# A change to a kernel

A Trainium2 kernel in raw Bass. Each change is traced through the code before it is run; then its result is given, and at the end why.

## The inputs

From the reference program:

~~~python
D_MODEL = 1024
BATCH = 1
SEQ = 512
DEPTH = 2
CTX_LEN = 256
GRID_W = 64
EPS = 1e-6
A_WIDTH = D_MODEL // 4
A_HEADS = 4
A_HEAD_DIM = A_WIDTH // A_HEADS
CHUNK = 128
B_WIDTH = D_MODEL // 2
B_HEADS = 4
B_V_DIM = B_WIDTH // B_HEADS
B_QK_DIM = B_V_DIM // 2
ROPE_AXIS_DIM = B_QK_DIM // 2
ROPE_THETA = 10000.0
Q_BLOCK = 128
C_WIDTH = D_MODEL // 4
C_CONV = 31
MIX_WIDTH = A_WIDTH + B_WIDTH + C_WIDTH
QK_COLS = B_HEADS * 2 * B_QK_DIM
COL_A = 0
COL_Q = COL_A + 2 * A_WIDTH
COL_K = COL_Q + QK_COLS
COL_V = COL_K + QK_COLS
COL_C = COL_V + B_WIDTH
IN_COLS = COL_C + 2 * C_WIDTH
D_FF = ((8 * D_MODEL // 3 + 127) // 128) * 128
FFN_CONV = 3
F32 = jnp.float32
HEAD_DIM = 64
A_HEADS_2 = 8
A_KV_HEADS = 2
A_GROUP = A_HEADS_2 // A_KV_HEADS
B_HEADS_2 = 8
NA_ROWS = 8
NA_COLS = 16
MLA_HEADS = 16
MLA_Q_LORA = 768
MLA_KV_LORA = 256
MLA_NOPE_DIM = 64
MLA_ROPE_DIM = 32
MLA_V_DIM = 64
D_FF_2 = 2816
CONV_WIDTH = 3
N_MOD = 6
DEEPNORM_ALPHA = (2 * DEPTH) ** 0.25
def setup_inputs(seed=0):
    out = dict(first_inputs(seed))
    for name, value in second_inputs(seed + 1).items():
        if name != "x":
            out[name + "_2"] = value
    return out
def setup_inputs(seed=0):
    import zlib
    import numpy as np
    out = dict(_drawn_inputs(seed))
    spreads = {}
    factors = {'ln_v_g': 3.447,
     'ln_v_b': 7.989,
     'b_s': 7.976,
     'q_norm_g': 6.572,
     'k_norm_g': 6.123,
     'subln_g': 2.703,
     'conv_b': 8.0,
     'ln_c_g': 4.355,
     'ln_c_b': 8.0,
     'ffn_conv_b': 5.193,
     'ctx_2': 8.0,
     'c_ctx_2': 4.069,
     'l0_q_gain_2': 8.0,
     'l0_k_gain_2': 8.0,
     'l0_rpb_2': 6.536,
     'l0_ln1_b_2': 2.817,
     'l0_conv_b_2': 8.0,
     'l0_ln2_b_2': 2.819,
     'l1_cq_gain_2': 8.0,
     'l1_ckv_gain_2': 8.0,
     'l1_w_uq_2': 5.805,
     'l1_ln1_b_2': 2.945,
     'l1_conv_b_2': 36.073,
     'l1_ln2_b_2': 2.876}
    for name, (base, spread) in spreads.items():
        noise = np.random.default_rng([zlib.crc32(name.encode()), seed]).standard_normal(out[name].shape)
        drawn = base * np.exp(spread * noise) if base else spread * noise
        out[name] = __import__('jax').numpy.asarray(drawn.astype(out[name].dtype))
    for name, factor in factors.items():
        out[name] = (out[name] * factor).astype(out[name].dtype)
    return out
~~~

## The kernel

This version passes the check below. Parts that the changes do not touch are left out, as marked.

~~~python
import math
from contextlib import ExitStack, contextmanager
import numpy as np
import concourse.bass as bass
from concourse import mybir
ALU = mybir.AluOpType
ACT = mybir.ActivationFunctionType
AX = mybir.AxisListType
F32 = mybir.dt.float32
F32R = mybir.dt.float32r
P = 128
D = 1024
DC = D // P
LAT, CTX = 512, 256
TOK = LAT + CTX
NTC = TOK // P
# ... lines 17 to 43 left out
    row, col = (pos // GRID_W).astype(np.float32), (pos % GRID_W).astype(np.float32)
# ... lines 45 to 71 left out
        self.res, self.add, self.square, self.log, self.root, self.sums = res, add, square, log, root, sums
def spans(toks):
    return [(0, LAT), (LAT, CTX)] if toks == TOK else [(0, toks)]
def build(nc, d, out):
# ... lines 76 to 133 left out
                                   Seam([(0, 256), (256, 256)], (0, 1), 2, {1: (0, -1)}, {1: (0, 1)}, {1: (0, 0)}, {1: (0, 3)}, {1: (0, 4)},
                                        {1: (0, 2)}))
            if blk == 0 and l == 0:
                L["ffn"][1][1].seam = Seam([(0, 256), (256, 256), (LAT, CTX)], (0, 2, 1), 2, {1: (0, 5), 2: (0, -1)}, {1: (0, 6), 2: (1, 3)},
                                           {1: (0, 5), 2: (1, 1)}, {1: (0, 7), 2: (1, 5)}, {1: (0, 7), 2: (1, 6)}, {1: (0, 6), 2: (1, 5)})
            layers.append(L)
    n_tiles = sum(x.n for x in lin)
    lin_of = [x for x in lin for _ in range(x.n)]
    kc_of = [x.kc for x in lin for _ in range(x.n)]
    pieces_of = [c if isinstance(c, list) else [(c, P)] for x in lin for c in x.cols]
    ahead_tiles = {x.t0 + 1 for x in lin if x.ahead}
    third_tiles = {x.t0 + 2 for x in lin if x.name == "w_out" and x.lead}
    weight_slot = []
    for t in range(n_tiles):
        weight_slot.append(2 if t in ahead_tiles or t in third_tiles else (t + sum(a < t for a in ahead_tiles)) % 2)
    slot_user = [max((u for u in range(t) if weight_slot[u] == weight_slot[t]), default=None) if weight_slot[t] < 2 else None for t in range(n_tiles)]
    slabs_of = [sum(len(pieces_of[k]) for k in range(t % 2, t + 1, 2)) for t in range(n_tiles)]
    ctx = ExitStack()
    with ctx:
        base = nc.sbuf_base
        arena = ctx.enter_context(nc.sbuf_tensor("arena", [P, (nc.sbuf_usable_end - base - 64) // 4], F32))
        at = [(base + 31) // 32 * 32]
        def place(name, shape, dt=F32, offset=None):
            nbytes = 4 * int(np.prod(shape[1:]))
            if offset is None:
# ... lines 159 to 166 stand in the diff
        HL = place("HL", [P, DC, TOK], F32R)
        big0 = at[0]
        BIG = place("BIG", [P, 22 * TOK])
        big = lambda c: BIG[:, c * TOK:(c + 1) * TOK]
        MH = place("MH", [P, HFF, TOK], F32R, big0)
        ML = place("ML", [P, HFF, TOK], F32R, big0 + HFF * TOK * 4)
        CQH = place("CQH", [P, 6, LAT], F32R, big0)
        CQL = place("CQL", [P, 6, LAT], F32R, big0 + 6 * LAT * 4)
        CKH = place("CKH", [P, 2, TOK], F32R, big0 + 12 * LAT * 4)
        CKL = place("CKL", [P, 2, TOK], F32R, big0 + 12 * LAT * 4 + 2 * TOK * 4)
        RAW = [place(f"RAW{i}", [P, KMAX, P]) for i in range(2)]
        SPH = [place(f"SPH{i}", [P, KMAX, P], F32R) for i in range(2)]
        SPL = [place(f"SPL{i}", [P, KMAX, P], F32R) for i in range(2)]
        pt0 = at[0]
        PT = place("PT", [P, NTC, LAT])
        vt0 = at[0]
        VT = place("VT", [P, NTC, 512])
        TMP = [place(f"TMP{i}", [P, TOK]) for i in range(3)]
        CST = place("CST", [P, CONST_COLS])
        PCOL = place("PCOL", [P, 2, P])
        MODS = [place(f"MOD{i}", [P, 2, 48]) for i in range(2)]
        MUL = place("MUL", [P, 2, 2, DC])
        SC = place("SC", [P, DC, 4])
        SCP = place("SCP", [P, DC, 32])
        SM = place("SM", [P, 40])
# ... lines 192 to 221 left out
        CACC = place("CACC", [P, 2, CONVW], F32, e0)
        WSN = place("WSN", [P, 4, P], F32, e0 + 6272 + 512 * 7)
        WST = place("WST", [P, 4, P], F32, e0 + 6272 + 512)
        BST = place("BST", [P, 2, P], F32, e0 + 6272 + 512 * 5)
        assert 8 * CONVW <= 6272 and 6272 + 512 * 11 <= 4 * TOK * 4
        BIAS = [[place(f"BIAS{r}{i}", [P, 4 * NEAR], F32, at0 + i * 16 * NEAR) for i in range(2)]
                for r, at0 in enumerate((e0, big0 + 2 * TOK * 4))]
        PTR = place("PTR", [P, 2 * NTC, LAT], F32, pt0)
        VRAW = place("VRAW", [P, 4, TOK], F32, vt0)
        VTB = place("VTB", [P, NTC, 512], F32, big0 + 14 * TOK * 4)
        HHF = place("HHF", [P, DC, TOK], F32, hh0)
        HLF = place("HLF", [P, DC, TOK], F32, hh0 + DC * TOK * 4)
        VTG = place("VTG", [P, NTC, P], F32, e0 + 32 * NEAR)
        KSW = TMP[2]
        r0 = big0 + 12 * LAT * 4 + 4 * TOK * 4
        RCQ = place("RCQ", [P, 6, LAT], F32, pt0)
        RTB = place("RTB", [P, 2, LAT], F32, vt0)
        RCK = place("RCK", [P, 2, TOK], F32, vt0 + 8 * LAT + 512)
        QR = [place(f"QR{i}", [P, LAT], F32, r0 + i * LAT * 4) for i in range(4)]
        KR = place("KR", [P, TOK], F32, r0 + 4 * LAT * 4)
        QN = [place(f"QN{i}", [P, LAT], F32, r0 + 4 * LAT * 4 + TOK * 4 + i * LAT * 4) for i in range(2)]
        KN = [place(f"KN{i}", [P, TOK], F32, r0 + 6 * LAT * 4 + (1 + i) * TOK * 4) for i in range(2)]
        EXR = [place(f"EXR{i}", [P, TOK], F32, r0 + 6 * LAT * 4 + (3 + i) * TOK * 4) for i in range(3)]
        VV = HHF[:, 0:3, LAT:TOK]
# ... lines 246 to 252 stand in the diff
        def sem(name):
            return ctx.enter_context(nc.semaphore(name))
        class S:
            hi_ready = sem("hi_ready")
            lo_ready = sem("lo_ready")
            tile_done = sem("tile_done")
            tile_free = sem("tile_free")
            part_done = sem("part_done")
            part_free = sem("part_free")
            const_landed = sem("const_landed")
            ws_landed = sem("ws_landed")
            bst_landed = sem("bst_landed")
            rope_landed = sem("rope_landed")
            swap_landed = sem("swap_landed")
            bias_filled = sem("bias_filled")
            bias_made = sem("bias_made")
            pe_step = sem("pe_step")
            act_step = sem("act_step")
            dve_step = sem("dve_step")
            pool_step = sem("pool_step")
            in_copied = sem("in_copied")
            par_turned = sem("par_turned")
            par_copied = sem("par_copied")
            c_ready = sem("c_ready")
# ... lines 277 to 293 left out
            rs_ready = sem("rs_ready")
            rs_done = sem("rs_done")
            rs_free = sem("rs_free")
            mean_in = sem("mean_in")
            mean_done = sem("mean_done")
            centered = sem("centered")
            h_mid = sem("h_mid")
            h_hi = sem("h_hi")
            h_ready = sem("h_ready")
            alpha_done = sem("alpha_done")
            gains_ready = sem("gains_ready")
            token_var = sem("token_var")
            inverse_ready = sem("inverse_ready")
            sq_single = sem("sq_single")
            squares_in = sem("squares_in")
            token_squares = sem("token_squares")
            shift_squared = sem("shift_squared")
            shift_copied = sem("shift_copied")
            shifted = sem("shifted")
            var_ready = sem("var_ready")
            x_done = sem("x_done")
            turned = sem("turned")
            turn_free = sem("turn_free")
            qk_ready = sem("qk_ready")
            mix_in = sem("mix_in")
# ... lines 319 to 324 stand in the diff
            pt_ready = sem("pt_ready")
            pt_dve = sem("pt_dve")
            r_pool = sem("r_pool")
            pool_weighed = sem("pool_weighed")
            dve_weighed = sem("dve_weighed")
            qrp_landed = [sem("qrp_landed0"), sem("qrp_landed1")]
            sub_in = sem("sub_in")
            rope_free = sem("rope_free")
            sig_done = sem("sig_done")
            ffn_conv = sem("ffn_conv")
            ffn_tap = sem("ffn_tap")
            ffn_silu = sem("ffn_silu")
            ffn_mid = sem("ffn_mid")
            ffn_hi = sem("ffn_hi")
            ffn_lo = sem("ffn_lo")
            lam_in = sem("lam_in")
            lam_done = sem("lam_done")
            lam_exp = sem("lam_exp")
            kv_in = sem("kv_in")
            cq_ready = sem("cq_ready")
            bias_free = sem("bias_free")
            hd_ready = sem("hd_ready")
            out_turned = sem("out_turned")
            out_copied_dve = sem("out_copied_dve")
            out_copied_act = sem("out_copied_act")
# ... lines 350 to 378 left out
        block = ctx.enter_context(nc.Block())
        def positive(value):
            return not isinstance(value, int) or value > 0
        class Walk:
            def __init__(self, eng):
                self.eng = eng
                self.made, self.taken = {}, {}
# ... lines 386 to 389 left out
            def one(self, sem, at=None):
                if at is None:
                    self.made[sem] = self.made.get(sem, 0) + 1
                    at = self.made[sem]
                self.last = (sem, at)
                return 1
# ... lines 396 to 541 left out
        def attention_groups(L):
# ... lines 543 to 546 left out
            def add_group(kind, seq, **k):
                q0, nq, j0, nj = seq
                groups.append(dict(q0=q0, nq=nq, j0=j0, nj=nj, kind=kind, **k))
            if blk == 0:
                slots = [18, 19, 20, 21, "T0", "T1", 2, 3]
                for h in range(4):
                    for seq in seqs:
                        add_group("diff", seq, slots=slots, maps=[(big(4 + h), big(8 + h), r) for r in halves],
                                  v=[lambda j, h=h: VT[:, j, h * P:(h + 1) * P]], rows=[slice(0, P)], dst=4 + h)
            elif l == 0:
                slots = ["T0", "T1", 5, "H4", "H5", "H6"]
                for p in range(4):
                    for seq in seqs:
                        add_group("plain", seq, slots=slots, maps=[(big(p), big(4) if p // 2 == e else KSW, halves[e]) for e in range(2)],
                                  v=[lambda j, p=p: VTG[:, j, 64 * (p // 2):64 * (p // 2) + 64]] * 2, rows=halves, dst=p)
                for p in range(4):
                    for seq in seqs:
                        add_group("plain" if seq[0] else "near", seq if seq[0] else (0, LAT, 0, 4), pair=p,
                                  slots=[0, 1] + ([5 + p, 9 + p] if p else ["H7", "L7"]) + ["T0", "T1", "T2", 5],
                                  maps=[(big(6 + p), big(10 + p), halves[e]) for e in range(2)],
                                  v=[lambda j, c=64 * (2 * p + e): VTB[:, j, c:c + 64] for e in range(2)], rows=halves, dst=4 + p)
            else:
                slots = ["T0", "T1", "T2", "E0", "E1", "E2"]
                for p in range(8):
                    add_group("mla", seqs[0], slots=slots, pair=p, rows=halves, dst=p,
                              v=[lambda j, p=p, e=e: VTP[p % 2][:, j // 2, P * (j % 2) + 64 * e:P * (j % 2) + 64 * e + 64] for e in range(2)])
            return groups
        before = dict(steps=0, rounds=0, act=0, dve=0, halves=0, pool=0, weighed=0)
        read = [(0, 0), (0, 0)]
        class Attention:
# ... lines 577 to 582 stand in the diff
                    self.steps += [(G, [u]) for u in range(NTC - 2)] if G["nq"] == LAT else [(G, [0, 1])]
                self.n = len(self.steps) + self.lag + 1
                self.late = L.get("late")
                self.pieces = {} if self.mla else {-1: (0,), 0: (1,), 1: (2, 3)} if self.diff else {-1: (0,), 0: (1, 2, 3)}
                self.evac_at = max(self.pieces, default=None)
                self.mix_at = {2: 0, 3: 1, 4: 6, 5: 7} if self.diff else {}
                self.tiles = {}
                if self.mla:
                    for n in range(len(self.steps)):
                        if n % 4 > 0 and n // 4 < 7:
                            self.tiles[n] = L["heads"][n // 4 + 1][n % 4 - 1]
                count = dict(rounds=before["rounds"], act=before["act"], dve=before["dve"])
                self.turned, self.copied = {}, {}
                self.by_pool, self.by_dve = [], []
                pool_n, dve_n = before["pool"], before["weighed"]
                for G, _ in self.steps:
                    pool_n += 2 if G["kind"] == "near" else 1
                    dve_n += 0 if G["kind"] == "near" else 1
                    self.by_pool.append(pool_n)
                    self.by_dve.append(dve_n)
                before.update(pool=pool_n, weighed=dve_n)
                def new(kind, act, dve, **k):
                    r = dict(kind=kind, n=count["rounds"], act=act, dve=dve, bank_act=read[-2][0], bank_dve=read[-2][1], **k)
                    count["rounds"] += 1
                    count["act"] += act
# ... lines 608 to 611 left out
                def turn_v(p):
                    return [new("v", True, False, pair=p, j0=j0, nj=nj) for j0, nj in ((0, 4), (4, 2))]
                self.first = turn_v(0) if self.mla else []
                self.rounds = []
                turned = 1
                for n in range(self.n):
                    m, c = n - self.lag, n - self.lag - 1
                    rr = []
                    if 0 <= m < len(self.steps):
                        G, blocks = self.steps[m]
                        chunks = [(e, j, b) for e in range(len(G["v"])) for j in range(G["nj"]) for b in range(len(blocks))]
                        size = 3 if len(chunks) == 6 else 4
                        parts = [chunks[k:k + size] for k in range(0, len(chunks), size)]
                        for k, part in enumerate(parts):
                            on_dve = not self.diff and (k == (1 if self.mla else 0) or k == 2 and m % 2 == 0)
                            rr.append(("p", not on_dve, on_dve, dict(step=m, chunks=part)))
                    out = 0 <= c < len(self.steps) and self.closes(c)
                    if self.diff and n > self.lag and not out and turned < 4:
                        rr += [("v", True, False, dict(pair=turned, j0=j0, nj=nj)) for j0, nj in ((0, 4), (4, 2))]
                        turned += 1
                    if out:
                        rr.insert(2 if self.mla else len(rr), ("o", True, not self.diff, dict(step=c)))
# ... lines 634 to 641 left out
                    if self.mla and 0 < n < len(self.steps) and n % 4 == 0:
# ... lines 643 to 648 left out
            def side(self, n, e):
                return 2 * (self.base["steps"] + n) + e
            def sides_end(self):
                return self.side(len(self.steps), 0)
            def step(self, n):
                return self.base["steps"] + n
            def weighed_by_pool(self, n, e):
                return e == 0 or self.steps[n][0]["kind"] == "near"
            def slot(self, n, e):
                slots = self.steps[n][0]["slots"]
                return SLOTS[slots[(2 * n + e) % len(slots)]]
            def slot_turned(self, n, e):
                m = n - len(self.steps[n][0]["slots"]) // 2
                return self.turned[m, e] if m >= 0 else 0
            def half_of(self, n):
                return self.base["halves"] + sum(self.closes(m) for m in range(n))
            def ring_cols(self, n):
                blocks = self.steps[n][1]
                at = 256 * (self.half_of(n) % 2) + P * (blocks[0] % 2)
                return slice(at, at + P * len(blocks))
            def out_parts(self, n, x, c):
                G, blocks = self.steps[n]
                if G["kind"] == "near":
                    return [(slice(P * (u % 2), P * (u % 2) + P), grid_block(x[:, c, 0:LAT], u)) for u in (blocks[-1] - 1, blocks[-1])]
                return [(slice(0, 256), x[:, c, self.out_cols(n)])]
            def out_cols(self, n):
# ... lines 675 to 684 stand in the diff
            def probs(self, n, e, b=0):
                G, blocks = self.steps[n]
                nk = G["nj"] * P
                ex = self.slot(n, e)
                if self.mla:
                    return ex[:, 0:nk].rearrange("p (h k) -> p h k", h=2)
                return ex[:, b * nk:(b + 1) * nk]
        def top_col(n, e, b=0, k=1):
            at = 4 * (n % 2) + 2 * e + b
            return ATT[:, at:at + k]
        def sum_col(n, e, b=0, k=1):
            at = 8 + 4 * (n % 2) + 2 * e + b
            return ATT[:, at:at + k]
        def inverse_col(n, e, b=0, k=1):
            at = 16 + 4 * (n % 4) + 2 * e + b
            return ATT[:, at:at + k]
        for L in layers:
            L["attention"] = Attention(L)
        def strips(r):
            out = []
            for e in range(2):
                k = [i for i, c in enumerate(r["chunks"]) if c[0] == e]
                if k:
                    out.append((e, sorted({r["chunks"][i][1] for i in k}), k[0]))
# ... lines 709 to 722 left out
        def _(sp):
# ... lines 724 to 768 left out
            def load_biases(A):
# ... lines 770 to 772 left out
                sp.wait_ge(S.s_done, A.side(near[0], 1) + 1)
# ... lines 774 to 808 left out
        def _(pool):
# ... lines 810 to 830 left out
            def attention(A):
                if A.mla:
# ... lines 833 to 835 left out
                for n, (G, blocks) in enumerate(A.steps):
                    nk = G["nj"] * P
                    for e in range(2):
                        if A.weighed_by_pool(n, e):
                            pool.wait_ge(S.r_pool, A.by_pool[n] - (1 if G["kind"] == "near" and e == 0 else 0))
                            for b in range(len(blocks)):
                                ex = A.slot(n, e)[:, b * nk:(b + 1) * nk]
                                last = pool.tensor_scalar(ex, ex, inverse_col(n, e, b), None, ALU.mult)
                            last.then_inc(S.pool_weighed, 1)
                    if A.mla and n % 4 == 1 and 1 <= n // 4 < 7:
                        p = n // 4 + 1
                        pool.wait_ge(S.hd_ready, p // 2 + 1)
                        pool.wait_ge(S.s_done, A.side(4 * (p - 1), 0))
# ... lines 849 to 851 left out
            stage_tokens(d["ctx"][0], CTX // P, LAT // P)
# ... lines 853 to 925 left out
        def _(pe):
# ... lines 927 to 937 left out
            def keep_clock(n, bank):
                for _ in range(n):
                    mm(bank[:, 0:P], IDENT, IDENT, True, True)
# ... lines 941 to 1090 left out
            def mixer_job(li, L, job):
# ... lines 1092 to 1122 left out
                elif kind == "turn":
                    use_stat(li, job)
                    if name[0] == "G":
                        c, nj = 2 + int(name[1]), T // P
                        pe.wait_ge(S.gmlp_ready, 2 * li + int(name[1]) + 1)
                    else:
                        c, nj = 12, NTC
                        pe.wait_ge(S.tile_free, L["w_in"].t0 + L["order"].index(c) + 1)
                    for j in range(nj):
# ... lines 1132 to 1142 left out
            def turn_tokens(j0, n, first):
                pe.wait_ge(S.x_landed[j0 > 0], 16 * first)
                rs_read()
                for j in range(j0, j0 + n):
                    if before := w.seen(S.in_copied, 1, 2):
                        pe.wait_ge(S.in_copied, before)
                    ps = (STAT, AUX)[j % 2]
                    for c in range(DC):
                        last = pe.transpose(ps[:, c * P:(c + 1) * P], XSTG[:, j * D + c * P:j * D + (c + 1) * P], IDENT)
# ... lines 1152 to 1158 left out
            def norm_parts(toks, center, chunk, full=True, summed=False):
                def statistics(n, grp):
# ... lines 1161 to 1181 left out
                    w.made[S.sq_used] = w.made.get(S.sq_used, 0) + len(squares)
# ... lines 1183 to 1194 left out
            def norm(groups, toks, center, chunk, full=True, summed=False):
                rs_read()
                statistics, broadcast = norm_parts(toks, center, chunk, full, summed)
                n0 = w.made.get(S.rs_done, 0)
# ... lines 1199 to 1231 left out
            def turn_chunks(batches):
                rs_read()
                for b in batches:
                    if before := w.seen(S.turn_free, 1, 2):
                        pe.wait_ge(S.turn_free, before)
                    ps = (STAT, AUX)[turns[0] % 2]
                    turns[0] += 1
                    for k, (src, n, rows) in enumerate(b):
                        last = pe.transpose(ps[:, k * n:(k + 1) * n], src, IDENT[rows, rows])
# ... lines 1241 to 1244 left out
            def attention(A, L):
# ... lines 1246 to 1250 left out
                def turn(r):
                    bank_free(r)
                    bank = turn_bank(r)
                    if r["kind"] == "p":
                        m = r["step"]
                        nk = A.steps[m][0]["nj"] * P
                        sides = {e for e, _, _ in r["chunks"]}
                        if A.diff:
                            pe.wait_ge(S.dve_weighed, A.by_dve[m])
                        elif A.steps[m][0]["kind"] == "near":
                            pe.wait_ge(S.pool_weighed, A.by_pool[m] - (0 if 1 in sides else 1))
                        else:
                            if 0 in sides:
                                pe.wait_ge(S.pool_weighed, A.by_pool[m])
                            if 1 in sides:
                                pe.wait_ge(S.dve_weighed, A.by_dve[m])
                        for k, (e, j, b) in enumerate(r["chunks"]):
                            at = b * nk + j * P
                            last = pe.transpose(bank[:, k * P:(k + 1) * P], A.slot(m, e)[:, at:at + P], IDENT)
                    else:
                        pe.wait_ge(S.tile_free, (L["heads"][r["pair"]][2] if A.mla else A.late).t0 + 1)
                        for k in range(r["nj"]):
                            j = r["j0"] + k
                            v = VV[:, j // 2, P * (j % 2):P * (j % 2) + P] if A.mla else big(12 + r["pair"])[:, j * P:(j + 1) * P]
                            last = pe.transpose(bank[:, k * P:(k + 1) * P], v, IDENT)
                    last.then_inc(S.t_done, 1)
                def scores(n, part):
# ... lines 1278 to 1298 stand in the diff
                            if part == 1:
                                last.then_inc(S.s_done, 1)
                        return
                    p, u = G["pair"], blocks[0]
                    if part == 0 and u == 0:
                        pe.wait_ge(S.qrp_landed[p % 2], 32 * (p // 2 + 1))
                        pe.wait_ge(S.tile_free, max(x.t0 for x in L["heads"][p][:2]) + 1)
                    for half in range(2):
                        keys = slice(384 * half, 384 * half + 384)
                        for e in range(2):
                            o = A.scores(n, e)[:, half, :]
                            if part == 0:
                                rows = slice(64 * e, 64 * e + 64)
                                mm(o, QN[p % 2][rows, u * P:(u + 1) * P], KN[p % 2][rows, keys], True, False)
                            else:
                                g = 2 * half + e
                                rows = slice(32 * g, 32 * g + 32)
                                last = mm(o, QRP[p % 2][rows, u // 2, P * (u % 2):P * (u % 2) + P], KR[rows, keys], False, True)
                                if half:
                                    last.then_inc(S.s_done, 1)
                def values(r):
                    G, blocks = A.steps[r["step"]]
                    bank_free(r)
                    pe.wait_ge(S.pt_ready, A.copied[r["step"]][0])
                    pe.wait_ge(S.pt_dve, A.copied[r["step"]][1])
                    at = 256 * (A.half_of(r["step"]) % 2)
                    if G["kind"] == "near":
# ... lines 1326 to 1328 left out
                        for u in (blocks[-1] - 1, blocks[-1]):
                            a = P * (u % 2)
                            for j in range(2):
                                for e, rows in enumerate(G["rows"]):
                                    last = mm(turn_bank(r)[rows, a:a + P], G["v"][e](near_values(u, j)), PTR[:, NTC * e + j, at + a:at + a + P],
                                              False, j == 1 and u == blocks[-1])
                        last.then_inc(S.t_done, 1)
                        return
                    for j in range(G["nj"]):
                        for e, rows in enumerate(G["rows"]):
                            last = mm(turn_bank(r)[rows, 0:256], G["v"][e](G["j0"] + j), PTR[:, NTC * e + j, at:at + 256],
                                      j == 0, j == G["nj"] - 1)
# ... lines 1341 to 1344 left out
                if A.mla:
# ... lines 1346 to 1354 left out
                for n in range(A.n):
# ... lines 1356 to 1368 left out
                    if A.mla:
                        for r in rr[2:]:
                            step(r)
                    if n < 3:
                        keep_clock(((13, 0, 0) if A.mla else (0, 0, 7) if A.diff else (0, 8, 0))[n], STAT if A.mla else AUX)
# ... lines 1374 to 1376 left out
                    if not A.mla:
                        for r in rr[2:]:
                            step(r)
                pe.wait_ge(S.exp_done, A.sides_end())
# ... lines 1381 to 1393 left out
            for li, L in enumerate(layers):
# ... lines 1395 to 1472 left out
                if blk == 0:
# ... lines 1474 to 1479 left out
                    m0 = w.made.get(S.rs_done, 0)
# ... lines 1481 to 1491 left out
                else:
                    key_sums, key_spread = norm_parts(TOK, False, lambda c: RCK[:, c, :])
                    query_sums, query_spread = norm_parts(LAT, False, lambda c: RCQ[:, c, :])
                    n0 = w.made.get(S.rs_done, 0)
# ... lines 1496 to 1556 left out
        def _(act):
# ... lines 1558 to 1604 left out
            def column_root(toks, dim, full):
                e, cols, std = norm_cols(w.made.get(S.std_ready, 0), toks, full)
# ... lines 1607 to 1612 left out
            def square_single(src, toks):
                if before := w.seen(S.sq_used, 1, 2):
                    act.wait_ge(S.sq_used, before)
                slot = w.made.get(S.sq_ready, 0) % 2
# ... lines 1617 to 1653 left out
            def rms_seam(x, shift):
# ... lines 1655 to 1669 left out
                def root(n):
                    a, m = seam.parts[n]
                    act.wait_ge(S.act_step, w.made[S.act_step])
# ... lines 1673 to 1751 left out
            def read_turns(dsts, n):
                for dst, cnt in dsts:
                    act.wait_ge(S.turned, w.seen(S.turned))
                    ps = (STAT, AUX)[turns[0] % 2]
                    turns[0] += 1
                    act.wait_ge(*w.last)
                    act.activation(dst, ps[:, 0:cnt * n].rearrange("p (j n) -> p j n", n=n), ACT.Copy)\
                        .then_inc(S.turn_free, w.one(S.turn_free))
            def attention(A, L, begin=None, mixed=None):
                def read_turn(r):
                    act.wait_ge(S.t_done, r["n"] + 1)
                    bank = turn_bank(r)
                    if r["kind"] == "p":
                        m = r["step"]
                        at = A.ring_cols(m)
                        size = at.stop - at.start
                        for e, js, k in strips(r):
                            src = bank[:, k * P:k * P + len(js) * size].rearrange("p (j n) -> p j n", n=size)
                            last = act.activation(PTR[:, NTC * e + js[0]:NTC * e + js[-1] + 1, at], src, ACT.Copy)
                    elif r["kind"] == "v":
                        p, j0, nj = r["pair"], r["j0"], r["nj"]
                        if A.diff:
                            last = act.activation(VT[:, j0:j0 + nj, p * P:(p + 1) * P], bank[:, 0:nj * P].rearrange("p (j n) -> p j n", n=P), ACT.Copy)
                        else:
                            last = act.activation(VTP[p % 2][:, j0 // 2:(j0 + nj) // 2, :],
                                                  bank[:, 0:nj * P].rearrange("p (a n) -> p a n", n=256), ACT.Copy)
                    else:
                        c = A.steps[r["step"]][0]["dst"]
                        if A.diff:
                            last = act.activation(big(c)[:, A.out_cols(r["step"])], bank[:, 0:256], ACT.Copy)
                        else:
                            for cols, dst in A.out_parts(r["step"], HH, c):
                                last = act.activation(dst, shaped(bank[:, cols], dst), ACT.Copy)
                    last.then_inc(S.pt_ready, 1)
                def exps(n, e):
# ... lines 1787 to 1793 stand in the diff
                    last.then_inc(S.exp_done, 1)
                def read_tile(n):
                    x, p = A.tiles[n], n // 4 + 1
                    split_next(x.t0)
                    act.wait_ge(S.tile_done, x.t0 + 1)
                    if x.name == "q_nope":
                        act.activation(QN[p % 2][:, :], STAT[:, 0:LAT], ACT.Copy, scale=MLA_SCALE).then_inc(S.tile_free, 1)
                    elif x.name == "k_nope":
                        act.activation(KN[p % 2][:, :], STAT[:, 0:TOK], ACT.Copy).then_inc(S.tile_free, 1)
                    else:
                        act.activation(VV, STAT[:, 0:TOK].rearrange("p (a n) -> p a n", a=3), ACT.Copy).then_inc(S.tile_free, 1)
                for r in A.first:
                    read_turn(r)
                def read_outs(n):
                    for r in A.rounds[n]:
                        if r["kind"] == "o":
                            read_turn(r)
                for n in range(A.n):
                    early = [r for r in A.rounds[n][:2] if r["act"] and r["kind"] == "p"]
                    late = [r for r in A.rounds[n][2:] if r["act"] and r["kind"] == "p"]
                    if A.mla:
                        for r in early:
                            read_turn(r)
                    if n < len(A.steps):
                        exps(n, 0)
                    if not A.mla:
# ... lines 1820 to 1825 left out
                    if A.mla:
# ... lines 1827 to 1848 left out
                if not A.mla:
                    read_outs(A.n - 1)
                act.wait_ge(S.pt_ready, A.end["act"])
                w.last = (S.exp_done, A.sides_end())
# ... lines 1853 to 1857 left out
            for li, L in enumerate(layers):
# ... lines 1859 to 1878 left out
                def copy_tokens(j, ps):
                    act.wait_ge(S.in_turned_tile, w.seen(S.in_turned_tile))
                    act.wait_ge(*w.last)
                    act.activation(X[:, :, j * P:(j + 1) * P], ps[:, :].rearrange("p (c n) -> p c n", n=P), ACT.Copy)\
# ... lines 1883 to 1908 left out
                if blk == 0:
# ... lines 1910 to 1924 left out
                    def read_stat(job, dst):
                        act.wait_ge(S.stat_written, stat_use(li, job) + 1)
                        nj = NTC if job[5] == "V" else T // P
                        act.activation(dst, STAT[:, 0:nj * P].rearrange("p (j n) -> p j n", n=P), ACT.Copy).then_inc(S.stat_read, 1)
# ... lines 1929 to 1953 left out
                    def mixed(c):
# ... lines 1955 to 1957 left out
                        act.wait_ge(S.act_step, w.made[S.act_step])
                        act.activation(HH[:, c, 0:T], big(10 + c)[:, 0:T], ACT.Copy).then_inc(S.mixed_hi, 1)
                    def evac(j, t, s):
# ... lines 1961 to 1963 left out
                        ps = LIN[s % 2][:, 0:toks]
                        if 4 <= c < 12:
                            name = f"{'K' if c >= 8 else 'Q'}{c % 4}"
                            square_of(name, [LIN[s % 2]])
                            act.activation(big(c)[:, 0:toks], ps, ACT.Identity, scale=par(li, "kg" if c >= 8 else "qg"))\
                                .then_inc(S.tile_free, w.one(S.tile_free, t + 1))
                        else:
                            act.activation(big(c)[:, 0:toks], ps, ACT.Gelu_apprx_tanh if c < 4 else ACT.Copy)\
# ... lines 1972 to 2161 left out
            for j, half in ((3, 0), (2, 1), (3, 1)):
                act.wait_ge(S.out_turned, half + 1)
                o, ps = out_half(j, half)
                act.activation(o, ps, ACT.Copy).then_inc(S.out_copied_act, 1)
        @block.vector
        def _(dve):
# ... lines 2168 to 2424 left out
                dve.tensor_tensor(x, x, cos, ALU.mult).then_inc(S.dve_step, w.one(S.dve_step))
                dve.wait_ge(*w.last)
                dve.tensor_tensor(x, x, tmp[:, 0:LAT], ALU.add).then_inc(S.dve_step, w.one(S.dve_step))
            def attention(A, L, begin=None, mixed=None):
                def read_turn(r):
                    dve.wait_ge(S.t_done, r["n"] + 1)
                    bank = turn_bank(r)
                    if r["kind"] == "p":
                        at = A.ring_cols(r["step"])
                        size = at.stop - at.start
                        for e, js, k in strips(r):
                            src = bank[:, k * P:k * P + len(js) * size].rearrange("p (j n) -> p j n", n=size)
                            last = dve.tensor_copy(PTR[:, NTC * e + js[0]:NTC * e + js[-1] + 1, at], src)
                    else:
                        dve.wait_ge(S.pt_ready, r["act_done"])
                        c = A.steps[r["step"]][0]["dst"]
                        for (cols, lo), (_, hi) in zip(A.out_parts(r["step"], HL, c), A.out_parts(r["step"], HH, c)):
                            last = dve.tensor_tensor(lo, shaped(bank[:, cols], lo), hi.bitcast(F32), ALU.subtract)
                    last.then_inc(S.pt_dve, 1)
                def maxima(n, late=()):
                    G, blocks = A.steps[n]
                    u = blocks[0]
                    if G["kind"] == "near" and u == 0:
                        dve.wait_ge(S.bias_landed[G["pair"] % 2], 512 * (G["pair"] // 2 + 1))
                    for e in range(2):
# ... lines 2450 to 2456 stand in the diff
                            ctx_top, all_top = ATT[:, 32 + e:33 + e], ATT[:, 34 + e:35 + e]
                            dve.tensor_reduce(ctx_top, ps[:, NEAR:2 * NEAR], AX.X, ALU.max).then_inc(S.dve_step, w.one(S.dve_step))
                            dve.wait_ge(*w.last)
                            dve.tensor_tensor_reduce(out=ps[:, 0:NEAR], in0=ps[:, 0:NEAR], in1=b, scale=1.0, scalar=ctx_top,
                                                     op0=ALU.add, op1=ALU.max, accum_out=all_top)\
                                .then_inc(S.bias_free, w.one(S.bias_free))
                            dve.wait_ge(*w.last)
# ... lines 2464 to 2470 stand in the diff
                                .then_inc(S.max_ready, 1)
                def invert(n, e):
                    G, blocks = A.steps[n]
                    k = len(blocks)
                    dve.wait_ge(S.exp_done, A.side(n, e) + 1)
                    total, inverse = sum_col(n, e, 0, k), inverse_col(n, e, 0, k)
                    done = S.r_pool if A.weighed_by_pool(n, e) else S.dve_step
                    dve.reciprocal(inverse, total).then_inc(done, w.one(done))
                def weigh(n):
                    G, blocks = A.steps[n]
                    nk, k = G["nj"] * P, len(blocks)
                    invert(n, 1)
                    if G["kind"] == "near":
                        return
                    dve.wait_ge(*w.last)
                    if A.diff:
                        dve.tensor_scalar(inverse_col(n, 1, 0, k), inverse_col(n, 1, 0, k), LAM[:, 5:6], None, ALU.mult)\
                            .then_inc(S.dve_step, w.one(S.dve_step))
                        return
                    for b in range(k):
                        ex = A.slot(n, 1)[:, b * nk:(b + 1) * nk]
                        last = dve.tensor_scalar(ex, ex, inverse_col(n, 1, b), None, ALU.mult)
                    last.then_inc(S.dve_weighed, 1)
                def subtract_maps(n):
                    G, blocks = A.steps[n]
                    nk = G["nj"] * P
                    dve.wait_ge(*w.last)
                    dve.wait_ge(S.pool_weighed, A.by_pool[n])
                    for b in range(len(blocks)):
                        p0, p1 = (A.slot(n, e)[:, b * nk:(b + 1) * nk] for e in range(2))
# ... lines 2501 to 2509 left out
                for n in range(A.n):
                    early = [r for r in A.rounds[n][:2] if r["dve"] and r["kind"] == "p"]
                    late = [r for r in A.rounds[n][2:] if r["dve"] and r["kind"] == "p"]
                    if A.mla:
# ... lines 2514 to 2549 left out
                if not A.mla:
# ... lines 2551 to 2648 left out
            for li, L in enumerate(layers):
# ... lines 2650 to 2693 left out
                if blk == 0:
# ... lines 2695 to 2752 left out
                    def gate(c):
                        nj = T // P
# ... lines 2755 to 2757 left out
                        dve.tensor_tensor(g.rearrange("p (j n) -> p j n", n=P), STAT[:, 0:T].rearrange("p (j n) -> p j n", n=P), BST[:, c:c + 1, :].to_broadcast([P, nj, P]), ALU.add)\
# ... lines 2759 to 2896 left out
                for half in range(2):
                    up, dn = L["ffn"][half]
                    f0 = half * HFF
                    def gate_or_val(j, t, s):
                        f = j // 2
                        dve.wait_ge(S.tile_done, t + 1)
                        ps = up_place(up, j, s)
                        if j % 2 == 0:
# ... lines 2905 to 2907 left out
                            for k, da, sa in ((0, 1, 0), (2, 0, 1)):
                                sp = spans(T)
                                dve.wait_ge(*w.last)
                                for n, (a, m) in enumerate(sp):
# ... lines 2912 to 2914 left out
                                    dve.scalar_tensor_tensor(out=g[:, a + da:a + da + m - 1], in0=ps[:, a + sa:a + sa + m - 1], scalar=tap(k), in1=g[:, a + da:a + da + m - 1], op0=ALU.mult, op1=ALU.add)\
# ... lines 2916 to 2918 left out
                        else:
                            dve.wait_ge(S.ffn_silu, w.seen(S.ffn_silu))
                            dve.wait_ge(*w.last)
                            dve.tensor_tensor(TMP[1][:, 0:T], TMP[0][:, 0:T], ps[:, 0:T], ALU.mult)\
# ... lines 2923 to 2981 left out
            for j, half in ((0, 0), (1, 0), (2, 0), (0, 1), (1, 1)):
                dve.wait_ge(S.out_turned, half + 1)
                o, ps = out_half(j, half)
                dve.tensor_copy(o, ps).then_inc(S.out_copied_dve, 1)
# ... lines 2986 to 3005 left out
~~~

## The check

Each version is built for the chip and then run in the instruction-level simulator with its race detector on. The run must end, and the outputs must be finite and agree with the reference within bounds. A version can fail by a data race, a semaphore race, a deadlock, NaN or inf, wrong values, a read of memory that it has not written, or a refusal by the build. The simulator fills memory that was never written with NaN and refuses most reads of bytes that still belong to an earlier tile. The race detector takes semaphore waits and drains, with what follows from them, as order. Queue order serves between TensorE's matmuls and transposes, except in the row-tile case below; on another engine it does not order a compute instruction's write after an earlier compute instruction's read, whatever the distance. It also counts as data races, when nothing orders them, two engines on one PSUM bank and 32-partition quadrant, reads included; two matmuls from different row tiles of one tiling mode into one bank and quadrant; and two Pool instructions in which different Q7 cores both read or both write the same 16 partitions, the cores being counted from each operand's start partition. A wait on an engine's compute instruction covers its earlier compute instructions. Most reads of SBUF or PSUM bytes last written under another tensor's name are refused, padding included.

## Change 1, to the kernel above

~~~diff
--- before.py
+++ after.py
@@ -159,8 +159,6 @@
                 offset = at[0]
                 at[0] += (nbytes + 31) // 32 * 32
             return nc.alloc_sbuf_tensor_at(name, shape, dt, offset=offset)
-        def bank(name):
-            return ctx.enter_context(nc.psum_tensor(name, [P, 1024], F32))
         X = place("X", [P, DC, TOK])
         hh0 = at[0]
         HH = place("HH", [P, DC, TOK], F32R)
@@ -246,7 +244,8 @@
         QRP = [HLF[:, 2 * i:2 * i + 2, LAT:TOK] for i in range(2)]
         VTP = [X[:, 3 * i:3 * i + 3, LAT:TOK] for i in range(2)]
         assert 12 * LAT * 4 + 4 * TOK * 4 + 6 * LAT * 4 + 6 * TOK * 4 <= 22 * TOK * 4
-        PS = [bank(f"PS{i}") for i in range(4)]
+        PSUM = ctx.enter_context(nc.psum_tensor("PSUM", [P, 4096], F32))
+        PS = [PSUM[:, 1024 * i:1024 * i + 1024] for i in range(4)]
         LIN = PS[0:2]
         STAT, AUX = PS[2], PS[3]
         biasd = nc.dram_tensor("bias_rows", (64, 120 * 32), F32, kind="Internal").ap()
@@ -319,6 +318,7 @@
             mix_hi = sem("mix_hi")
             mix_ready = sem("mix_ready")
             s_done = sem("s_done")
+            score_part = sem("score_part")
             max_ready = sem("max_ready")
             exp_done = sem("exp_done")
             t_done = sem("t_done")
@@ -577,6 +577,7 @@
             def __init__(self, L):
                 self.diff, self.mla = L["blk"] == 0, L["blk"] == 1 and L["l"] == 1
                 self.lag = 3 if self.diff else 2
+                self.pairs = not self.mla
                 self.base = dict(before)
                 self.steps = []
                 for G in attention_groups(L):
@@ -675,10 +676,18 @@
                 G, blocks = self.steps[n]
                 at = G["q0"] + P * (blocks[-1] - 1)
                 return slice(at, at + 256)
+            def score_place(self, n, e):
+                G, blocks = self.steps[n]
+                size = G["nj"] * P * len(blocks)
+                if not self.mla:
+                    at = 1536 * (n % 2) + (768 if size == TOK else 1024) * (1 - e)
+                else:
+                    at = 1024 * ((2 * n + e) % 3)
+                return PSUM[:, at:at + max(size, 512)]
             def scores(self, n, e, b=0):
                 G, blocks = self.steps[n]
                 nk = G["nj"] * P
-                ps = PS[e] if self.mla else PS[(2 * n + e) % 3]
+                ps = PS[e] if self.mla else self.score_place(n, e)
                 if self.mla:
                     return ps[:, :].rearrange("p (h k) -> p h k", h=2)[:, :, 0:nk // 2]
                 return ps[:, b * nk:(b + 1) * nk]
@@ -1278,21 +1287,27 @@
                     G, blocks = A.steps[n]
                     ring = 2 if A.mla else 3
                     at = G["q0"] + blocks[0] * P
+                    if part == 0 and A.pairs and A.side(n, 0) >= 2:
+                        pe.wait_ge(S.exp_done, A.side(n, 0) - 2)
                     for e in range(2):
-                        if part == 0 and A.side(n, e) >= ring:
+                        if part == 0 and not A.pairs and A.side(n, e) >= ring:
                             pe.wait_ge(S.exp_done, A.side(n, e) - ring + 1)
                     if not A.mla:
                         for e in range(2):
                             qt, kt, rows = G["maps"][e]
-                            ps = PS[(2 * n + e) % 3]
+                            ps = A.score_place(n, e)
                             nk = G["nj"] * P
                             if G["kind"] == "near":
                                 a = NEAR * part
                                 keys = kt[rows, LAT:TOK] if part else near_keys(kt[rows, 0:LAT], blocks[0])
                                 last = mm(ps[:, a:a + NEAR], qt[rows, at:at + P], keys, True, True)
                             elif nk == TOK:
-                                a, m = ((0, 512), (512, 256))[part]
+                                a, m = ((0, 256), (256, 512))[part] if A.pairs and e == 0 else ((0, 512), (512, 256))[part]
+                                if A.pairs and part == 1 and e == 1:
+                                    pe.wait_ge(S.score_part, w.made[S.score_part])
                                 last = mm(ps[:, a:a + m], qt[rows, at:at + P], kt[rows, a:a + m], True, True)
+                                if A.pairs and part == 0 and e == 0:
+                                    last.then_inc(S.score_part, w.one(S.score_part))
                             else:
                                 k0, a = G["j0"] * P, at + part * P
                                 last = mm(ps[:, part * nk:(part + 1) * nk], qt[rows, a:a + P], kt[rows, k0:k0 + nk], True, True)
@@ -1787,7 +1802,7 @@
                     G, blocks = A.steps[n]
                     if A.slot_turned(n, e):
                         act.wait_ge(S.t_done, A.slot_turned(n, e))
-                    act.wait_ge(S.max_ready, A.side(n, e) + 1)
+                    act.wait_ge(S.max_ready, A.side(n, 1 if A.pairs else e) + 1)
                     for b in range(len(blocks)):
                         ex, ps, top, total = A.probs(n, e, b), A.scores(n, e, b), top_col(n, e, b), sum_col(n, e, b)
                         last = act.activation(ex, ps, ACT.Exp, bias=top, accum_out=total)
@@ -2450,7 +2465,7 @@
                         if e:
                             for r in late:
                                 read_turn(r)
-                        dve.wait_ge(S.s_done, A.side(n, e) + 1)
+                        dve.wait_ge(S.s_done, A.side(n, 1 if A.pairs else e) + 1)
                         if G["kind"] == "near":
                             ps = A.scores(n, e)
                             b = BIAS[G["pair"] % 2][e][:, NEAR * u:NEAR * u + NEAR]
@@ -2464,7 +2479,7 @@
                             dve.tensor_scalar(top_col(n, e), all_top, -1.0, None, ALU.mult).then_inc(S.max_ready, 1)
                         elif len(blocks) == 2:
                             nk = G["nj"] * P
-                            both = PS[(2 * n + e) % 3][:, 0:2 * nk].rearrange("p (b k) -> p b k", b=2)
+                            both = A.score_place(n, e)[:, 0:2 * nk].rearrange("p (b k) -> p b k", b=2)
                             dve.tensor_reduce(top_col(n, e, 0, 2), both, AX.X, ALU.max, negate=True).then_inc(S.max_ready, 1)
                         else:
                             dve.tensor_reduce(top_col(n, e), A.scores(n, e), AX.XY if A.mla else AX.X, ALU.max, negate=True)\
~~~

### Trace

1. The hunks in order.
- The helper `bank(name)` goes.
- One tensor `PSUM` of [128, 4096] fp32 replaces four of 1024, and `PS[i]` becomes a slice of it.
- A semaphore `score_part` is added.
- `self.pairs = not self.mla` is added.
- `score_place` gives the columns of a step and side. `scores` uses it outside mla.
- PE scores get one `exp_done` wait per step, a new split of side 0 when `nk == TOK`, and an increment of and a wait on `score_part`.
- `exps` waits for `max_ready` of side 1.
- `maxima` waits for `s_done` of side 1.
- The two-block reduce reads through `score_place`.

2. PSUM space and names. 4096 fp32 is 16 KiB per partition, the size the Trainium skill's page "PSUM — Partial Sum Buffer" gives, and the four old tensors filled the same. `PS[2]` is columns 2048-3071, banks 4 and 5, and `PS[3]` is banks 6 and 7. The uses printed, such as `LIN[s % 2][:, 0:toks]` and `ps[:, :].rearrange(...)`, slice an AP and stay valid. Every access goes under one name, so no foreign-name read arises.

3. Placement for size 768. For n even, side 1 takes columns 0-767 (bank 0 and half of bank 1), and side 0 takes 768-1535 (the other half of bank 1 and bank 2). For n odd the base is 1536, so banks 3 to 5 are used. Side 0 writes 768-1023, then 1024-1535; side 1 writes 0-511, then 512-767. Each matmul stays inside one bank. The old split on side 0 would have crossed column 1024, and the new one, `((0, 256), (256, 512))`, does not.

4. Placement for size 512. A context step has nj = 2 and two blocks; a near step has nj = 4, one block, and two parts of NEAR = 256 columns. Side 0 lies at 1024-1535 (bank 2) and side 1 at 0-511 (bank 0). For odd n these are banks 5 and 3. Both parts of a side fit its bank, and no bank is shared between sides.

5. Do two row tiles meet in bank 1? Side 0 uses the first half of the rows and side 1 the second. Side 0 part 0 writes bank 1 and increments `score_part`. Side 1 part 1 first executes `pe.wait_ge(S.score_part, w.made[S.score_part])`. The increment sits on the matmul itself, so the wait orders the pair. Side 1 part 0 is in bank 0 and side 0 part 1 in bank 2. All matmuls here have start and stop set, so a cleared written bit destroys no sum.

6. Reuse of the banks. Step n reuses the places of n-2. Its two exps bring `exp_done` to side(n-2,1)+1 = side(n,0)-2, exactly the new wait. With base 0, n = 2 waits for 2 and n = 3 for 4. At n = 1 the wait is for 0. Step n+1 writes banks 3 to 5 while ACT reads 0 to 2. A new `Attention` restarts n at 0, but the loop ends with `pe.wait_ge(S.exp_done, A.sides_end())`, which closes a parity change.

7. Engines in the shared bank 1. DVE now starts side 0 only when `s_done` covers side 1, so PE has left the bank. ACT starts exp of side 0 only when `max_ready` covers side 1, so DVE has left it. PE returns only after both exps. The near path writes its biased scores into `ps` before `max_ready`, so it is covered too. Counts of `s_done`, `max_ready` and `exp_done` are unchanged.

8. Does the stronger ACT wait close a cycle? `maxima(n, late)` runs `read_turn(r)` for late rounds between the sides. If it gets late rounds, exps(n,0) now depends on them. In diff no "p" round goes to DVE, so late is empty. In the plain groups the third round goes to DVE when m is even.

9. Taking m = 6, n = 8, if groups have 4 latent and 1 context step: step 4 closes, so m = 5 ends with an "o" round. At m = 6 the round p1 takes the turn bank that "o" used, and p2 follows p1 on PE. ACT reads an "o" outside mla after exps of the next iteration, as the final `read_outs(A.n - 1)` suggests. If DVE is called with late between the sides, the chain would be exps(8,0), side 1 maximum, p2, p1, "o", exps(8,0). Whether the non-mla branch passes late rounds to `maxima`, and where PE issues p1, stands in lines left out. The default `late=()` shows that some calls pass none. This stays open.

10. Side effects. `w.one(S.score_part)` changes PE's `w.last`; the printed PE lines do not use it after attention. Only PE increments and waits on `score_part`, in step, so no foreign increment meets the wait. In mla `pairs` is false, so `score_place` is not called and the old waits remain; its unused 1024-column formula has no effect.

11. Operands. ACT and DVE read spans over two banks starting at column 768, element aligned, as the old spans of 768 also crossed a bank. The two-block view `[:, 0:2 * nk]` has 512 columns within the returned slice. These are legal.

12. Weighing. The riskiest new access is side 1 part 1 into bank 1 beside side 0, closed by the `score_part` wait; the readers are closed by the two side-1 waits. The only remaining suspicion is a cycle through late DVE rounds in the plain groups, which the printed lines do not establish. The forecast is a pass, with deadlock the main alternative.

Verdict before the run: it passes the check (chance of passing: 62 in 100).

### Result

The version passed the check.

## Why change 1 passed

A near version failed with a data race:

~~~text
PsumBankConflict: PSUM bank conflict (core 0): PE WRITE(PSUM) and the earlier PE WRITE(PSUM) both use PSUM bank 1, partitions 0-31, and nothing orders them: the earlier instruction is PE instruction #1289 and engine PE is only synchronized with PE instructions through #1271. PSUM collision: two Tensor Engine matmuls from different row tiles (stationary operands at SBUF partitions 64 and 0, tiling mode 64x128) write the same PSUM bank quadrant (partitions 0-127 and 0-127) without ordering. The PE array runs different row tiles of one tiling mode concurrently; on trn2 this is NRT error 1004 (PSUM_COLLISION) at 4 or more fp32 columns per matmul and silently wrong sums at 1-2 columns.
[cut]
~~~

From that version to this one:

~~~diff
--- before.py
+++ after.py
@@ -319,4 +319,5 @@
             mix_ready = sem("mix_ready")
             s_done = sem("s_done")
+            score_part = sem("score_part")
             max_ready = sem("max_ready")
             exp_done = sem("exp_done")
@@ -680,5 +681,5 @@
                 size = G["nj"] * P * len(blocks)
                 if not self.mla:
-                    at = 1536 * (n % 2) + (768 if size == TOK else 1024) * e
+                    at = 1536 * (n % 2) + (768 if size == TOK else 1024) * (1 - e)
                 else:
                     at = 1024 * ((2 * n + e) % 3)
@@ -1302,6 +1303,10 @@
                                 last = mm(ps[:, a:a + NEAR], qt[rows, at:at + P], keys, True, True)
                             elif nk == TOK:
-                                a, m = ((256, 512), (0, 256))[1 - part] if A.pairs and e else ((0, 512), (512, 256))[part]
+                                a, m = ((0, 256), (256, 512))[part] if A.pairs and e == 0 else ((0, 512), (512, 256))[part]
+                                if A.pairs and part == 1 and e == 1:
+                                    pe.wait_ge(S.score_part, w.made[S.score_part])
                                 last = mm(ps[:, a:a + m], qt[rows, at:at + P], kt[rows, a:a + m], True, True)
+                                if A.pairs and part == 0 and e == 0:
+                                    last.then_inc(S.score_part, w.one(S.score_part))
                             else:
                                 k0, a = G["j0"] * P, at + part * P
@@ -1798,5 +1803,5 @@
                     if A.slot_turned(n, e):
                         act.wait_ge(S.t_done, A.slot_turned(n, e))
-                    act.wait_ge(S.max_ready, A.side(n, e) + 1)
+                    act.wait_ge(S.max_ready, A.side(n, 1 if A.pairs else e) + 1)
                     for b in range(len(blocks)):
                         ex, ps, top, total = A.probs(n, e, b), A.scores(n, e, b), top_col(n, e, b), sum_col(n, e, b)
@@ -2461,5 +2466,5 @@
                             for r in late:
                                 read_turn(r)
-                        dve.wait_ge(S.s_done, A.side(n, e) + 1)
+                        dve.wait_ge(S.s_done, A.side(n, 1 if A.pairs else e) + 1)
                         if G["kind"] == "near":
                             ps = A.scores(n, e)
~~~

The most fragile place is the bank shared by both sides of a 768-column step. For even `n`, side 1 holds columns 0-767 and side 0 holds 768-1535, so both use bank 1; for odd `n` they share bank 4. The sides use different row tiles, which queue order does not separate. Side 0 part 0 fills 768-1023 and increments `score_part`. Side 1 part 1, at 512-767, first runs `pe.wait_ge(S.score_part, w.made[S.score_part])`. The other two matmuls use banks 2 and 0.

The near version had side 0 at 0 and side 1 at 768, with no wait. Its side 1 part 0 wrote 768-1023 and its side 0 part 1 wrote 512-767, both in bank 1. The message names bank 1 and stationary operands at partitions 64 and 0, which fits this pair. The rule on row tiles stands in the message, the stated check and the Trainium skill's PSUM page.

Readers need order too. `dve.wait_ge(S.s_done, A.side(n, 1 if A.pairs else e) + 1)` keeps DVE off the bank until PE has finished, and the matching `max_ready` wait keeps ACT off it until DVE has finished. A version without only these two waits was not run. Reuse two steps later is closed by the wait for `exp_done` at `A.side(n, 0) - 2`.

On a chip. No chip run of this version is shown, and a pass in the simulator leaves that open.

The trace in hindsight. The forecast was right. Step 5 decided it, with step 7 for the readers and step 6 for reuse. Recounted: `exp_done` reaches side(n,0)-2 after step n-2, which gives 2 at n = 2 and 4 at n = 3 with base 0; 768-column steps fill banks 0 to 2 or 3 to 5. Steps 8 and 9 left open a cycle through late DVE rounds, and step 9 guessed at calls in left-out lines; the pass shows that no such deadlock occurs in this program. Step 10 also relied on what the printed PE lines show of `w.last`. The trace did not examine what used banks 0 to 5 just before the first scores, whose ordering lines are partly left out; the run reported no conflict there.

To carry over. Then check that each reading engine waits for all the earlier engine's work in that bank, not just its own columns.
